# A change to a kernel

A Trainium2 kernel in raw Bass. Each change is traced through the code before it is run; then its result is given, and at the end why.

## The inputs

From the reference program:

~~~python
D_MODEL = 1024
BATCH = 1
SEQ = 512
DEPTH = 2
DEC_BATCH = 8
DEC_SEQ = 16
PAST_LEN = 1024
CHUNK = 64
N_MIXERS = 2
N_ATTN = (DEPTH + 1) // 2
N_GMLP = DEPTH // 2
N_HEADS = 8
HEAD_DIM = D_MODEL // N_HEADS
N_KV_HEADS = 2
ROPE_FRAC_DIV = 4
ROPE_THETA = 500000.0
N_IDX_HEADS = 8
IDX_DIM = 64
TOPK_MAX = 256
Q_BLOCK = 128
O_Q = N_HEADS * HEAD_DIM
O_K = O_Q + N_KV_HEADS * HEAD_DIM
O_V = O_K + N_KV_HEADS * HEAD_DIM
O_QI = O_V + N_IDX_HEADS * IDX_DIM
O_KI = O_QI + IDX_DIM
ATTN_PROJ = O_KI + N_IDX_HEADS
D_GM = D_MODEL
GM_GROUPS = 8
GM_CHUNK = 128
D_FF = 2816
CONV_W = 3
PLE_DIM = 256
EPS = 1e-6
NEG_INF = -1e30
kernel_name = 'hybrid_dsa_gmlp_streaming_step'
_drawn_inputs = setup_inputs
def setup_inputs(seed: int = 0) -> dict:
    key = jax.random.key(seed)
    ks = jax.random.split(key, 32)
    f32 = jnp.float32
    def nrm(k, shape, scale):
        return jax.random.normal(k, shape, f32) * scale
    def gain(k, shape):
        return 1.0 + 0.05 * jax.random.normal(k, shape, f32)
    return {
        'x_prompt': nrm(ks[0], (BATCH, SEQ, D_MODEL), 1.0),
        'x_sample': nrm(ks[1], (DEC_BATCH, DEC_SEQ, D_MODEL), 1.0),
        'cache_k': nrm(ks[2], (N_ATTN, DEC_BATCH, PAST_LEN, N_KV_HEADS, HEAD_DIM), 1.0),
        'cache_v': nrm(ks[3], (N_ATTN, DEC_BATCH, PAST_LEN, N_KV_HEADS, HEAD_DIM), 1.0),
        'cache_kidx': nrm(ks[4], (N_ATTN, DEC_BATCH, PAST_LEN, IDX_DIM), 1.0),
        'state_ffn_conv': nrm(ks[5], (DEPTH, DEC_BATCH, CONV_W - 1, 2 * D_FF), 1.0),
        'p_prompt': nrm(ks[6], (DEPTH, BATCH, SEQ, PLE_DIM), 1.0),
        'p_sample': nrm(ks[7], (DEPTH, DEC_BATCH, DEC_SEQ, PLE_DIM), 1.0),
        'norm_mix': gain(ks[8], (DEPTH, D_MODEL)),
        'attn_w_in': nrm(ks[9], (N_ATTN, D_MODEL, ATTN_PROJ), D_MODEL ** -0.5),
        'attn_q_norm': gain(ks[10], (N_ATTN, HEAD_DIM)),
        'attn_k_norm': gain(ks[11], (N_ATTN, HEAD_DIM)),
        'attn_w_out': nrm(ks[12], (N_ATTN, N_HEADS * HEAD_DIM, D_MODEL), (N_HEADS * HEAD_DIM) ** -0.5),
        'gmlp_w_in': nrm(ks[13], (N_GMLP, D_MODEL, 2 * D_GM), D_MODEL ** -0.5),
        'gmlp_v_norm': gain(ks[14], (N_GMLP, D_GM)),
        'gmlp_w_spatial': nrm(ks[15], (N_GMLP, GM_GROUPS, GM_CHUNK, GM_CHUNK), GM_CHUNK ** -0.5),
        'gmlp_b_spatial': gain(ks[16], (N_GMLP, GM_GROUPS, GM_CHUNK)),
        'gmlp_w_out': nrm(ks[17], (N_GMLP, D_GM, D_MODEL), D_GM ** -0.5),
        'norm_ffn': gain(ks[18], (DEPTH, D_MODEL)),
        'ffn_w_up': nrm(ks[19], (DEPTH, D_MODEL, 2 * D_FF), D_MODEL ** -0.5),
        'ffn_conv_w': nrm(ks[20], (DEPTH, CONV_W, 2 * D_FF), CONV_W ** -0.5),
        'ffn_conv_b': nrm(ks[21], (DEPTH, 2 * D_FF), 0.01),
        'ffn_w_down': nrm(ks[22], (DEPTH, D_FF, D_MODEL), D_FF ** -0.5),
        'norm_ple': gain(ks[23], (DEPTH, D_MODEL)),
        'ple_w_gate': nrm(ks[24], (DEPTH, D_MODEL, D_MODEL), D_MODEL ** -0.5),
        'ple_w_proj': nrm(ks[25], (DEPTH, PLE_DIM, D_MODEL), PLE_DIM ** -0.5),
    }
def setup_inputs(seed=0):
    import zlib
    import numpy as np
    out = dict(_drawn_inputs(seed))
    spreads = {}
    factors = {'attn_q_norm': 6.177, 'ffn_conv_b': 6.374, 'norm_ple': 5.291, 'gmlp_b_spatial': 2.678}
    for name, (base, spread) in spreads.items():
        noise = np.random.default_rng([zlib.crc32(name.encode()), seed]).standard_normal(out[name].shape)
        drawn = base * np.exp(spread * noise) if base else spread * noise
        out[name] = __import__('jax').numpy.asarray(drawn.astype(out[name].dtype))
    for name, factor in factors.items():
        out[name] = (out[name] * factor).astype(out[name].dtype)
    return out
~~~

## The kernel

This version passes the check below. Parts that the changes do not touch are left out, as marked.

~~~python
from contextlib import ExitStack
import concourse.bass as bass
from concourse import mybir
F32, F32R, BF16 = mybir.dt.float32, mybir.dt.float32r, mybir.dt.bfloat16
ACT = mybir.ActivationFunctionType
ALU = mybir.AluOpType
AX = mybir.AxisListType.X
P = 128
D = 1024
KC = D // P
TP, NB, TQ = 512, 8, 16
TS = NB * TQ
T = TP + TS
TT = T // P
PAST = 1024
KEYS = PAST + TQ
H, G, R = 8, 2, 4
HI = 8
DI = 64
# ... lines 20 to 23 left out
WU = 256
CONV_ROOM = 7424
EPS = 1e-6
SCALE = float(P) ** -0.5
NEG = -1e30
# ... lines 29 to 36 stand in the diff
def counts(keys):
    return {k: n + 1 for n, k in enumerate(keys)}
def phases():
    out = [("qkv", [KC] * 9), ("attn_out", [KC] * 4)]
# ... lines 41 to 47 left out
PH = phases()
UNITS = [(name, i, k) for name, ks in PH for i, k in enumerate(ks)]
# ... lines 50 to 58 stand in the diff
for _k, _w in zip(UNITS, WIDTH):
    OFFSET.append(OFFSET[-1] + P * _k[2] * _w)
OPERANDS = ["mix0", "attn", "ffn0", "ple0", "mix1", "gate", "ffn1", "ple1"]
NORMS = ["mix0", "ffn0", "ple0", "mix1", "ffn1", "ple1"]
def bass_hybrid_step(nc, weights, xT_in, pT_in, gains_in, qkgain_in, rope_in, ident_in, onehot_in, qeq_in,
                     keyT_in, val_in, kidxT_in, pastT_in, convw_in, vgain_in, spat_in, spat_s_in, sbias_in,
                     yT_out, k_out, v_out, ki_out, gv_out, conv_out):
    with ExitStack() as ctx:
        def sb(name, shape, dt=F32, stack=ctx):
            return stack.enter_context(nc.sbuf_tensor(name, shape, dt))
        def sem(name):
            return ctx.enter_context(nc.semaphore(name))
        with ExitStack() as ix:
            kidx_b = [sb(f"kidx_b{i}", [P, KEYS], F32, ix) for i in range(2)]
            score_s = sb("score_s", [P, KEYS], F32, ix)
            w_sel = sb("w_sel", [P, 4, 2, 2 * TQ], F32, ix)
            bias_s = sb("bias_s", [P, KEYS], BF16, ix)
            w_rows = sb("w_rows", [P, P], F32, ix)
            relu_last = sb("relu_last", [P, KEYS], F32, ix)
            qeq = sb("qeq", [P, TQ], F32, ix)
            found = sb("found", [P, 8], F32, ix)
            guess = sb("guess", [P, 2], mybir.dt.int32, ix)
        xT = sb("xT", [P, KC, T])
        w_raw = [sb(f"w_raw{i}", [P, KC * WU]) for i in range(2)]
# ... lines 83 to 88 stand in the diff
        inv_rms = sb("inv_rms", [P, T])
        ident = sb("ident", [P, P])
# ... lines 91 to 97 left out
        rcol = sb("rcol", [P, 8, TT])
        warm = sb("warm", [P, 1])
        at = ExitStack()
        qT = sb("qT", [P, H, T], F32, at)
        kT = sb("kT", [P, G, T], F32, at)
        vtok = sb("vtok", [P, TT, G * P], F32, at)
        qiT = sb("qiT", [P, HI // 2, TP], F32, at)
# ... lines 105 to 117 left out
        rope = sb("rope", [P, TT, 48], F32, pj)
        qkgain = sb("qkgain", [P, 2, P], F32, pj)
        hstat = sb("hstat", [P, 3, TT * 2], F32, pj)
        rope_q = sb("rope_q", [P, 4, TT, 16], F32, pj)
        q_scale = sb("q_scale", [P, 1], F32, pj)
        score_p = [None] + [sb(f"score_p{j}", [P, (j + 1) * P], F32, pj) for j in range(1, 4)]
        relu_p = [sb(f"relu_p{i}", [P, TP], F32, pj) for i in range(2)]
        best = sb("best", [P, 4, 8], F32, pj)
        pj.close()
        ad = ExitStack()
        key_b = [sb(f"key_b{i}", [P, G, KEYS], F32, ad) for i in range(KV)]
        val_b = [sb(f"val_b{i}", [P, 9, G * P], F32, ad) for i in range(KV)]
        bias_p = [sb(f"bias_p{j}", [P, (j + 1) * P], BF16, ad) for j in range(4)]
        onehot = sb("onehot", [P, NB * P], BF16, ad)
        probs = [sb(f"probs{i}", [P, KEYS], F32, ad) for i in range(2)]
# ... lines 133 to 140 stand in the diff
            sb("before_proj", [P, 8, T], F32, over)
            proj = sb("proj", [P, KC, T], F32, over)
# ... lines 143 to 149 left out
        w_hi_1 = sb("w_hi_1", [P, KC * WU], F32R)
        w_lo_1 = sb("w_lo_1", [P, KC * WU], F32R)
# ... lines 152 to 172 left out
        def w_hi(u):
            return slots_hi[u >= BASE["attn_out"]][u % 2]
        def w_lo(u):
            return slots_lo[u >= BASE["attn_out"]][u % 2]
        psum = ctx.enter_context(nc.psum_tensor("psum", [P, 8, 512], F32))
        flat = psum[:, :, :].rearrange("p b c -> p (b c)")
        NU = len(UNITS)
        FIRST = {name: BASE[name] for name, _ in PH}
        LAST = {name: BASE[name] + len(ks) - 1 for name, ks in PH}
        by_pool = [KI]
# ... lines 183 to 190 left out
        w_hi_ready, n_w_hi_ready = sem("w_hi_ready"), counts(range(NU))
        s_w0, w0_hi, w0_lo = sem("s_w0"), sem("w0_hi"), sem("w0_lo")
        w_lo_ready, n_w_lo_ready = sem("w_lo_ready"), counts([u for u in range(NU) if u not in by_pool])
        w_lo_pool, n_w_lo_pool = sem("w_lo_pool"), counts(by_pool)
# ... lines 195 to 202 left out
        squared, n_squared = sem("squared"), counts(norm_keys)
# ... lines 204 to 215 left out
        row_sum, n_row_sum = sem("row_sum"), counts(row_norms)
        row_rms, n_row_rms = sem("row_rms"), counts(row_norms)
# ... lines 218 to 225 stand in the diff
        s_kout = sem("s_kout")
        s_vout = sem("s_vout")
        s_kiout = sem("s_kiout")
        idx_s = [(m, c, r) for m in range(NB // 2) for c in range(3) for r in range(2)]
# ... lines 230 to 236 stand in the diff
        s_kidx = [sem("s_kidx0"), sem("s_kidx1")]
        kidx_new, n_kidx_new = sem("kidx_new"), counts(range(NB // 2))
        s_qeq, s_onehot = sem("s_qeq"), sem("s_onehot")
        rope_q_ready, q_scale_ready = sem("rope_q_ready"), sem("q_scale_ready")
        s_xr = sem("s_xr")
        pool_zero, n_pool_zero = sem("pool_zero"), counts(["w_sel"])
        w_rows_ready, n_w_rows_ready = sem("w_rows_ready"), counts([0])
        w_rows_turned, n_w_rows_turned = sem("w_rows_turned"), counts([0])
        w_sel_ready, n_w_sel_ready = sem("w_sel_ready"), counts([0])
# ... lines 246 to 252 left out
        S0, S1 = H, H + NB
# ... lines 254 to 270 left out
        v_sq, n_v_sq = sem("v_sq"), counts(range(TT))
        v_rms, n_v_rms = sem("v_rms"), counts([0])
        v_norm, n_v_norm = sem("v_norm"), counts(range(TT))
# ... lines 274 to 304 left out
        def f32(ap):
            return ap.bitcast(F32)
# ... lines 307 to 310 left out
        def after_projection(eng):
            eng.wait_ge(free_act, n_free_act[LAST["qkv"], 1])
            eng.wait_ge(turned_out, len(n_turned_out))
            eng.wait_ge(s_kout, 32)
        def lower_part(eng, u):
            if u in by_pool:
                eng.wait_ge(w_lo_pool, n_w_lo_pool[u])
# ... lines 318 to 320 left out
        def _(sp):
            def load_unit(u):
# ... lines 323 to 325 left out
                sp.dma_start(w_raw[u % 2][:, 0:n // P],
                             weights[OFFSET[u]:OFFSET[u + 1]].rearrange("(p c) -> p c", p=P)).then_inc(w_loaded[u % 2], 16)
# ... lines 328 to 330 left out
            sp.dma_start(w_raw[0][:, 0:half], first[:, 0:half]).then_inc(s_w0, 16)
            sp.dma_start(xT[:, 1:2, :], xT_in[:, 1:2, :]).then_inc(s_x[1], 16)
            sp.dma_start(w_raw[0][:, half:], first[:, half:]).then_inc(w_loaded[0], 16)
# ... lines 334 to 359 left out
            for b in range(NB):
                if b >= KV:
                    sp.wait_ge(logits, n_logits[S0 + b - KV])
# ... lines 363 to 365 left out
                if b < KV:
                    sp.dma_start(val_b[b][:, 0:8, :], val_in[b]).then_inc(s_val[b], 16)
                    sp.dma_start(val_b[b][0:TQ, 8, :], vtok[TQ * b:TQ * b + TQ, TT - 1, :]).then_inc(s_val[b], 16)
# ... lines 369 to 396 left out
                done = first_ple + 5
            for n in range(KC):
# ... lines 399 to 405 stand in the diff
                if c == 0:
                    pe.wait_ge(s_kidx[m % 2], 32 * (m // 2 + 1))
                    pe.wait_ge(kidx_new, n_kidx_new[m])
                if m or c:
                    pe.wait_ge(relu_s_act, n_relu_s_act[divmod(3 * m + c - 1, 3)])
                    pe.wait_ge(relu_s_dve, n_relu_s_dve[divmod(3 * m + c - 1, 3)])
                for r in range(2):
                    rows = slice(DI * r, DI * r + DI)
                    pe.matmul(psum[:, r, 0:w], qi_two[rows, m, :], kidx_b[m % 2][rows, k0:k0 + w],
                              start=True, stop=True).then_inc(idx_s_ready, 1)
            def sel(m, c, k0, w):
                if m == c == 0:
                    pe.wait_ge(w_sel_ready, n_w_sel_ready[0])
                pe.wait_ge(relu_s_act, n_relu_s_act[m, c])
                pe.wait_ge(relu_s_dve, n_relu_s_dve[m, c])
                for r in range(2):
                    k = m // 2 + 2 * r
                    last = pe.matmul(psum[32 * k:32 * k + 32, 4 + c, 0:w], w_sel[:, k, m % 2, :],
                                     relu_s[m % 2][r][:, k0:k0 + w], start=(m % 2 == 0), stop=(m % 2 == 1))
                if c == 2:
                    last.then_inc(sel_done, 1)
            def head_pair(n):
                if n:
                    pe.wait_ge(relu_p_ready, n_relu_p_ready[2 * n - 1])
                for half in range(2):
                    j, h = idx_p[2 * n + half]
# ... lines 432 to 443 stand in the diff
            after_projection(pe)
            def scores(s):
                kind, a, h = att[s]
                if kind == "p":
                    if S1 <= s < S1 + 3:
                        pe.wait_ge(exp_done, n_exp_done[S1 - 1])
                    elif s >= 3:
# ... lines 451 to 454 left out
                    pe.matmul(psum[:, s % 3, 0:w], ident_b[:, :], bias_p[a][:, :], start=True, stop=False)
                    pe.matmul(psum[:, s % 3, 0:w], qT[:, h, P * a:P * a + P], kT[:, h // R, 0:w],
# ... lines 457 to 507 left out
            def turn_rows(s):
                pe.wait_ge(o_scaled, n_o_scaled[s])
                pe.transpose(psum[:, 6 + s % 2, P:2 * P], o_row[s % 2][:, :], ident[:, :]).then_inc(o_turned, 1)
# ... lines 511 to 521 left out
        def _(pe):
# ... lines 523 to 554 left out
            def product_a(u, hi, lo, ready=None):
# ... lines 556 to 560 left out
                for j, tiles in enumerate((range(4), (4,))):
                    free(u, j)
                    if u == INDEX_AFTER + 1 and j:
                        pe.wait_ge(relu_p_ready, len(n_relu_p_ready))
# ... lines 565 to 625 left out
            def row_stats(norm):
                pe.wait_ge(summed, n_summed[norm, KC - 1])
                for i in range(2):
                    last = pe.matmul(psum[:, 6 + i, 0:T // 2], ones[:, :], square_sum[:, i * T // 2:(i + 1) * T // 2],
                                     start=True, stop=True)
                last.then_inc(row_sum, 1)
            def col_stats(norm):
                pe.wait_ge(summed, n_summed[norm, KC - 1])
                for t in range(TT):
                    last = pe.matmul(psum[:, 5, t:t + 1], square_sum[:, P * t:P * t + P], ones[:, 0:1],
                                     start=True, stop=True)
                last.then_inc(col_sum, 1)
            def turn(i, e):
                if (i, e) not in n_turned:
                    return
                pe.wait_ge(z_done, n_z_done[i])
                before = [k for k in n_turned if k[1] == e and k[0] < i]
# ... lines 643 to 654 stand in the diff
                last.then_inc(turned, 1)
            def extra(u, j):
                name, i, _ = UNITS[u]
                if name == "qkv" and i == j == 0:
                    pe.wait_ge(s_const, 16 * 5)
                    pe.wait_ge(s_const_pool, 2)
                    pe.transpose(psum[:, 5, P:2 * P], qkgain[:, 0, :], ident[:, :])
                    col_stats("mix0")
                if name == "qkv" and i == KI + 1 and j == 0:
                    turn(KI, 0)
# ... lines 665 to 671 stand in the diff
                    col_stats("mix1")
                    row_stats("mix1")
# ... lines 674 to 681 left out
            def mix(n):
# ... lines 683 to 688 left out
                for t in range(TT):
# ... lines 690 to 695 left out
            for i in range(9):
                if i == KI:
                    product_ki(i, a_hi_0, a_lo_0)
# ... lines 699 to 705 stand in the diff
            for l in range(2):
                if l:
# ... lines 708 to 719 left out
                                  (lambda k: pe.wait_ge(h_lo, n_h_lo[l, off_part[q] + k])) if i == 0 else None)
                product_proj(FIRST[f"ple{l}"], l)
# ... lines 722 to 728 stand in the diff
                    if c == 0 and m >= 2:
# ... lines 730 to 742 stand in the diff
            act.activation(score_s[:, :], flat[:, 2048:2048 + KEYS], ACT.Identity, bias=found[:, 0:1]).then_inc(score_taken, 1)
        def attention_act(act, split_hi):
            after_projection(act)
            def turn_out_probs(s):
# ... lines 747 to 750 left out
                if kind == "p":
                    w = a + 1
                    src = psum[:, 3 + s % 3, 0:P * w].rearrange("p (i r) -> p i r", r=P)
# ... lines 754 to 757 left out
            def take_out(s):
                kind, a, h = att[s]
                act.wait_ge(out_ready, n_out_ready[s])
                if kind == "s" and a + KV < NB:
                    b = a + KV
                    act.dma_start(val_b[b % KV][:, 0:8, :], val_in[b]).then_inc(s_val[b % KV], 16)
                    act.dma_start(val_b[b % KV][0:TQ, 8, :], vtok[TQ * b:TQ * b + TQ, TT - 1, :]).then_inc(s_val[b % KV], 16)
                o = psum[:, 6 + s % 2, 0:P]
                act.wait_ge(sum_inverse, n_sum_inverse[s])
                act.activation(o_row[s % 2][:, :], o, ACT.Copy, scale=stat[:, 3, s:s + 1]).then_inc(o_scaled, 1)
# ... lines 768 to 794 left out
        def gated_mlp_act(act, split_hi, root_col, root_row, operand_hi, square_x):
# ... lines 796 to 817 left out
            act.activation(rcol[:, 6, :], rcol[:, 5, :], ACT.Sqrt, bias=eps[:, 0:1], scale=1.0 / D).then_inc(v_rms, 1)
# ... lines 819 to 838 left out
        def _(act):
# ... lines 840 to 842 left out
            def split_hi(u):
# ... lines 844 to 849 left out
                act.activation(w_hi(u)[:, 0:n], w_raw[u % 2][:, 0:n], ACT.Copy).then_inc(w_hi_ready, 1)
# ... lines 851 to 858 left out
            def root_row(norm):
                act.wait_ge(row_sum, n_row_sum[norm])
                act.activation(rms[:, :].rearrange("p (a t) -> p a t", a=2), psum[:, 6:8, 0:T // 2], ACT.Sqrt,
                               bias=eps[:, 0:1], scale=1.0 / D).then_inc(row_rms, 1)
# ... lines 863 to 866 left out
            for n in range(KC):
                act.wait_ge(x_load[n], 16)
                operand_hi("mix0", n, a_hi_0, xT[:, n, :], 0)
                if n == 0:
                    act.wait_ge(s_w0, 16)
                    act.activation(w_hi(0)[:, 0:WU * KC // 2], w_raw[0][:, 0:WU * KC // 2], ACT.Copy).then_inc(w0_hi, 1)
                if n == 1:
                    act.wait_ge(w_loaded[0], 16)
                    act.activation(w_hi(0)[:, WU * KC // 2:], w_raw[0][:, WU * KC // 2:], ACT.Copy)\
                       .then_inc(w_hi_ready, 1)
# ... lines 877 to 893 left out
            def project(i):
# ... lines 895 to 900 left out
                if 2 <= i < V:
                    act.wait_ge(turned, n_turned[i - 2, 0 if i - 2 == KI else 1])
                if i == KI + 2:
                    act.wait_ge(s_kiout, 32)
                if i == KI:
                    act.wait_ge(product, n_product[i, 0])
                    act.activation(halves(z_ki[0:WKI, :]), psum[0:WKI, 0:2, 0:T // 2], ACT.Copy).then_inc(free_act, 1)
                    act.wait_ge(product, n_product[i, 1])
                    for t in range(TT):
                        last = act.activation(dst[:, t, 0:WKI], psum[:, 2, WKI * t:WKI * t + WKI], ACT.Copy,
                                              scale=rcol[:, 4, t:t + 1])
                    last.then_inc(free_act, 1)
                    turn_out(i - 1, 0)
                    turn_out(i - 1, 1)
                    return
                for j, tiles in enumerate((range(4), (4,))):
                    act.wait_ge(product, n_product[i, j])
                    for t in tiles:
                        last = act.activation(dst[:, t, :],
                                              psum[:, 2 * j + t % 4 // 2, WU * (t % 2):WU * (t % 2) + WU],
                                              ACT.Copy, scale=rcol[:, 4, t:t + 1])
# ... lines 922 to 928 stand in the diff
                        act.wait_ge(free_act, n_free_act[i, j])
                        head_squares(i, tiles)
# ... lines 931 to 937 stand in the diff
                        for h in range(2):
                            zh = z[i % 2][:, t, P * h:P * h + P]
                            last = act.activation(zh, zh, ACT.Copy, scale=hstat[:, 2, 2 * t + h:2 * t + h + 1])
                    last.then_inc(head_normed, 1)
            def turn_out(i, e):
                if (i, e) in n_turned:
                    act.wait_ge(turned, n_turned[i, e])
                    src = flat[:, 2048 + 1024 * e:2048 + 1024 * e + T]
                    if Q <= i < KU:
                        h = 2 * (i - Q) + e
                        if h == 0:
                            act.wait_ge(q_scale_ready, 1)
                        act.activation(qT[:, h, 0:TP], src[:, 0:TP], ACT.Copy, scale=q_scale[:, 0:1])
                        last = act.activation(q_smp[:, :, TQ * h:TQ * h + TQ], seqs(src[:, TP:T]), ACT.Copy,
# ... lines 952 to 959 stand in the diff
                            for r in range(2):
                                last = act.activation(qi_two[DI * r:DI * r + DI, :, c:c + TQ],
                                                      src[a:a + DI, TP + 64 * r:TP + 64 * r + 64]
                                                      .rearrange("p (m q) -> p m q", q=TQ), ACT.Copy)
                    else:
                        last = act.activation(kiT[:, :], src, ACT.Copy)
                    last.then_inc(turned_out, 1)
# ... lines 967 to 973 stand in the diff
            for n in range(KC):
# ... lines 975 to 1052 left out
        def search(dve, link, bits):
            for bit in bits:
                if bit == 30:
                    dve.wait_ge(score_taken, n_score_taken[0])
                dve.tensor_scalar(bias_s[:, :], score_s[:, :], f32(guess[:, 0:1]), 0.0, ALU.is_ge, ALU.add,
                                  accum_out=found[:, 1:2]).then_inc(counted, 1)
                dve.wait_ge(counted, n_counted[bit])
                link(dve.tensor_scalar(guess[:, 1:2], found[:, 1:2], TOPK_S - 0.5, float(1 << bit), ALU.is_lt, ALU.mult))
                if bit:
                    link(dve.scalar_tensor_tensor(out=guess[:, 0:1], in0=guess[:, 1:2], scalar=1 << (bit - 1),
                                                  in1=guess[:, 0:1], op0=ALU.bitwise_xor, op1=ALU.bitwise_xor))
# ... lines 1064 to 1078 stand in the diff
                link(dve.tensor_scalar(bias_p[j][:, :], score_p[j][:, :], TAKEN / 2, NEG, ALU.is_gt, ALU.mult))
                dve.memset(bias_p[j][0:64, P * j + 64:P * j + P], NEG).then_inc(bias_ready, 1)
            def inverse_sum(s):
                dve.wait_ge(exp_done, n_exp_done[s])
                dve.reciprocal(stat[:, 3, s:s + 1], stat[:, 2, s:s + 1]).then_inc(sum_inverse, 1)
            def row_max(s):
                if s:
                    inverse_sum(s - 1)
                kind, a, h = att[s]
                src = psum[:, s % 3, 0:P * (a + 1)] if kind == "p" else flat[:, 0:KEYS]
                dve.wait_ge(logits, n_logits[s])
                dve.tensor_reduce(stat[:, 1, s:s + 1], src, AX, ALU.max, negate=True).then_inc(neg_max, 1)
            link(dve.memset(bias_p[0][:, :], 0.0))
            dve.memset(bias_p[0][0:64, 64:P], NEG).then_inc(bias_ready, 1)
            row_max(0)
# ... lines 1094 to 1101 stand in the diff
                for _ in range(2):
                    find([1, 2])
# ... lines 1104 to 1108 left out
            for s in range(S1, NA):
                row_max(s)
# ... lines 1111 to 1121 left out
        def _(dve):
            links = [0]
            def link(ins):
                links[0] += 1
                ins.then_inc(chain, 1)
                dve.wait_ge(chain, links[0])
            def split_lo(u):
                if u >= NU:
                    return
                n = (OFFSET[u + 1] - OFFSET[u]) // P
                dve.wait_ge(w_hi_ready, n_w_hi_ready[u])
                dve.tensor_tensor(w_lo(u)[:, 0:n], w_raw[u % 2][:, 0:n], f32(w_hi(u)[:, 0:n]), ALU.subtract)\
                   .then_inc(w_lo_ready, 1)
            def operand_lo(stage, n, hi, lo, src, gain=None):
                dve.wait_ge(op_hi, n_op_hi[stage, n])
                dve.scalar_tensor_tensor(out=lo[:, n, :], in0=src, scalar=1.0 if gain is None else gains[:, gain, n:n + 1],
                                         in1=f32(hi[:, n, :]), op0=ALU.mult, op1=ALU.subtract).then_inc(op_lo, 1)
            def inverse_col(norm):
                dve.wait_ge(col_sum, n_col_sum[norm])
                dve.tensor_scalar(rcol[:, 0, :], psum[:, 5, 0:TT], 1.0 / D, EPS, ALU.mult, ALU.add).then_inc(col_ms, 1)
# ... lines 1142 to 1146 left out
                dve.tensor_tensor(rcol[:, 4, :], rcol[:, 2, :], rcol[:, 3, :], ALU.mult).then_inc(col_inv, 1)
# ... lines 1148 to 1158 left out
            for n in range(KC):
# ... lines 1160 to 1163 left out
                if n == 0:
                    dve.wait_ge(w0_hi, 1)
                    dve.tensor_tensor(w_lo(0)[:, 0:WU * KC // 2], w_raw[0][:, 0:WU * KC // 2],
                                      f32(w_hi(0)[:, 0:WU * KC // 2]), ALU.subtract).then_inc(w0_lo, 1)
                if n == 1:
# ... lines 1169 to 1175 stand in the diff
                zv = zz[:, :, 0:heads * width].rearrange("p t (h d) -> p t h d", d=width)
                x1, x2 = zv[:, :, :, 0:half], zv[:, :, :, half:2 * half]
                n = heads * half
                tmp = [zs[:, :, m * 64:m * 64 + n].rearrange("p t (h d) -> p t h d", d=half) for m in range(4)]
                cos = rope[:, :, tab:tab + half].unsqueeze(2).broadcast_to([P, TT, heads, half])
                sin = rope[:, :, tab + half:tab + 2 * half].unsqueeze(2).broadcast_to([P, TT, heads, half])
                cos1 = cos2 = cos
                sin1 = sin2 = sin
                if tables is not None:
                    cos1, sin2, cos2, sin1 = [tables[:, m].unsqueeze(2).broadcast_to([P, TT, heads, half]) for m in range(4)]
                dve.tensor_tensor(tmp[0], x1, cos1, ALU.mult)
                dve.tensor_tensor(tmp[1], x2, sin2, ALU.mult)
                dve.tensor_tensor(tmp[2], x2, cos2, ALU.mult)
                link(dve.tensor_tensor(tmp[3], x1, sin1, ALU.mult))
                dve.tensor_tensor(x1, tmp[0], tmp[1], ALU.subtract)
# ... lines 1191 to 1199 left out
            def sum_heads(n):
                j, h = idx_p[n]
                dve.wait_ge(relu_p_ready, n_relu_p_ready[n])
                w = P * (j + 1)
                src, acc, wcol = relu_p[n % 2][:, 0:w], score_p[j][:, :], wi[:, j, h:h + 1]
                if h == 0:
                    ins = dve.tensor_scalar(acc, src, wcol, None, ALU.mult)
                else:
                    dve.wait_ge(summed_heads, n_summed_heads[n - 1])
                    ins = dve.scalar_tensor_tensor(out=acc, in0=src, scalar=wcol, in1=acc, op0=ALU.mult, op1=ALU.add)
                ins.then_inc(summed_heads, 1)
                if h == HI - 1:
                    dve.wait_ge(summed_heads, n_summed_heads[n])
                    link(dve.memset(score_p[j][0:64, P * j + 64:P * j + P], NEG))
            def project(i):
# ... lines 1215 to 1221 left out
                if i == INDEX_AFTER:
                    dve.wait_ge(w_rows_turned, n_w_rows_turned[0])
                    dve.wait_ge(pool_zero, n_pool_zero["w_sel"])
                    for par in range(2):
                        last = dve.tensor_copy(w_sel[:, :, par, TQ * par:TQ * par + TQ],
                                               psum[:, 7, 0:P].rearrange("p (k e q) -> p k e q", e=2, q=TQ)[:, :, par, :])
                    last.then_inc(w_sel_ready, 1)
                left = 31 - sum(sum(BITS[k]) for k in BITS if k < i)
                early, late = BITS.get(i, (0, 0))
                search(dve, link, range(left - 1, left - 1 - early, -1))
                left -= early
                if i == V:
                    return
                if i:
                    dve.wait_ge(z_done, n_z_done[i - 1])
# ... lines 1237 to 1261 stand in the diff
                    link(rotate(zz, 1, DI, 8, 32))
                    dve.tensor_copy(zz[:, :, DI:2 * DI], zz[:, :, 0:DI]).then_inc(z_done, 1)
                    dve.wait_ge(s_qeq, 16)
                    for par in range(2):
                        last = dve.tensor_tensor(w_rows[:, 64 * par:64 * par + 64].rearrange("p (h q) -> p h q", q=TQ),
                                                 qeq[:, :].unsqueeze(1).broadcast_to([P, 4, TQ]),
                                                 wi[:, TT - 1, :].rearrange("p (h e) -> p e h", e=2)[:, par, :].unsqueeze(2).broadcast_to([P, 4, TQ]),
# ... lines 1269 to 1274 stand in the diff
                        if c == 0 and m >= 2:
# ... lines 1276 to 1283 stand in the diff
            for i in range(9):
                project(i)
                if i == INDEX_AFTER:
                    index_dve()
            after_projection(dve)
            attention_dve(dve, link, split_lo, find, mark)
# ... lines 1290 to 1297 left out
            for i in range(4):
                split_lo(FIRST["attn_out"] + i + 1)
# ... lines 1300 to 1303 left out
            for l in range(2):
                if l:
# ... lines 1306 to 1313 left out
                    for t in range(TT):
                        dve.scalar_tensor_tensor(out=v_tok[:, t, :], in0=v_tok[:, t, :], scalar=rcol[:, 7, t:t + 1],
                                                 in1=vgain[:, :], op0=ALU.mult, op1=ALU.mult).then_inc(v_norm, 1)
                    for i in range(4):
                        u = FIRST["gmlp_u"] + i
                        split_lo(u + 1)
                        for j in range(2):
# ... lines 1321 to 1336 left out
                            dve.tensor_tensor(u_act[:, :], u_act[:, :], mixed[:, :], ALU.mult).then_inc(gated, 1)
# ... lines 1338 to 1344 left out
                for q, np_ in enumerate(PARTS):
                    for i in range(np_):
# ... lines 1347 to 1355 left out
                        for j in range(2):
                            dve.wait_ge(product, n_product[u, j])
                            dve.tensor_tensor(halves(ci[j][:, 2:2 + TP]), bank2(j, 256), halves(inv_rms[:, 0:TP]), ALU.mult)
                            dve.tensor_tensor(padded18(ci[j]), seqs(psum[:, 2 * j + 1, 256:384]), seqs(inv_rms[:, TP:T]),
                                              ALU.mult).then_inc(free_dve, 1)
                        for j in range(2):
# ... lines 1362 to 1365 left out
                            dve.scalar_tensor_tensor(out=co[j][:, :], in0=ci[j][:, 0:CW], scalar=convw[:, l, ch, 0:1],
                                                     in1=co[j][:, :], op0=ALU.mult, op1=ALU.add).then_inc(conv_done, 1)
# ... lines 1368 to 1375 left out
                        dve.tensor_tensor(g_lo[:, i, :], hidden[:, :], f32(g_hi[:, i, :]), ALU.subtract).then_inc(h_lo, 1)
# ... lines 1377 to 1418 left out
        def gated_mlp_pool(pool):
            for n in range(KC):
# ... lines 1421 to 1423 left out
                if n == 0:
                    pool.wait_ge(v_norm, len(n_v_norm))
                    pool.dma_start(gv_out, v_tok[:, TT - 1, :]).then_inc(s_gv, 16)
        @block.gpsimd
        def _(pool):
            pool.memset(ones[:, :], 1.0).then_inc(s_const_pool, 1)
            pool.memset(eps[:, :], EPS).then_inc(s_const_pool, 1)
            def add_squares(norm):
                for n in range(KC):
# ... lines 1433 to 1442 left out
                                pool.wait_ge(col_sum, n_col_sum[NORMS[i - 1]])
                        ins = pool.tensor_copy(square_sum[:, :], square[:, k % 2, :])
# ... lines 1445 to 1450 stand in the diff
                pool.tensor_tensor(rope_q[:, m], rope[:, :, tab:tab + 16],
                                   qkgain[:, 0, 16 * half:16 * half + 16].unsqueeze(1).broadcast_to([P, TT, 16]), ALU.mult)\
                    .then_inc(rope_q_ready, 1)
# ... lines 1454 to 1468 stand in the diff
                for r in range(2):
                    rows, c = slice(DI * r, DI * r + DI), TP + TQ * (m + 4 * r)
                    ins = pool.tensor_copy(kidx_b[m % 2][rows, PAST:KEYS], kiT[rows, c:c + TQ])
                ins.then_inc(kidx_new, 1)
            pool.wait_ge(z_done, n_z_done[KU])
            pool.dma_start(k_out[0:TP].rearrange("(t p) c -> p t c", p=P), z[KU % 2][:, 0:4, :]).then_inc(s_kout, 16)
            pool.dma_start(k_out[TP:T], z[KU % 2][:, 4, :]).then_inc(s_kout, 16)
            pool.wait_ge(free_act, n_free_act[V, 1])
# ... lines 1477 to 1479 left out
            for b in range(NB):
                if b >= KV:
                    pool.wait_ge(logits, n_logits[S0 + b - KV])
                pool.tensor_copy(key_b[b % KV][:, :, PAST:KEYS], kT[:, :, TP + TQ * b:TP + TQ * b + TQ]).then_inc(key_new, 1)
# ... lines 1484 to 1576 left out
    data = {
        "weights": weights,
        "xT": chunked(both(a["x_prompt"], a["x_sample"])),
        "pT": np.stack([chunked(both(a["p_prompt"][l], a["p_sample"][l])) for l in range(2)], axis=1),
        "gains": gains.reshape(6, KC, P).transpose(2, 0, 1),
        "qkgain": np.broadcast_to(np.stack([a["attn_q_norm"][0], a["attn_k_norm"][0]])[None], (P, 2, P)),
# ... lines 1583 to 1617 left out
~~~

## The check

Each version is built for the chip and then run in the instruction-level simulator with its race detector on. The run must end, and the outputs must be finite and agree with the reference within bounds. A version can fail by a data race, a semaphore race, a deadlock, NaN or inf, wrong values, a read of memory that it has not written, or a refusal by the build. The simulator fills memory that was never written with NaN and refuses most reads of bytes that still belong to an earlier tile.

## Change 1, to the kernel above

~~~diff
--- before.py
+++ after.py
@@ -29,8 +29,8 @@
 TAKEN = -3e38
 TOPK_P, TOPK_S = 128, 256
 KV = 3
-BITS = {4: (4, 2), 5: (4, 2), 6: (4, 2), 7: (3, 2), 8: (3, 0)}
-LATE_BITS = 5
+BITS = {3: (3, 2), 4: (4, 2), 5: (4, 2), 6: (4, 2), 7: (4, 0), 8: (2, 0)}
+LATE_BITS = 2
 ZQ, ZK, ZV, ZQI, ZKI, ZW, ZEND = 0, 1024, 1280, 1536, 2048, 2112, 2120
 PADW = 2 + TP + NB * (2 + TQ) + 16
 CW = TP + NB * (2 + TQ)
@@ -50,9 +50,9 @@
 BASE = {}
 for _n, (_name, _i, _k) in enumerate(UNITS):
     BASE.setdefault(_name, _n)
-KI, Q, KU, V = 2, 3, 7, 8
-ZSTART = [ZQI, ZQI + WU, ZKI, ZQ, ZQ + WU, ZQ + 2 * WU, ZQ + 3 * WU, ZK, ZV]
-INDEX_AFTER = 3
+QI, KI, Q, KU, V = (0, 2), 1, 3, 7, 8
+ZSTART = [ZQI, ZKI, ZQI + WU, ZQ, ZQ + WU, ZQ + 2 * WU, ZQ + 3 * WU, ZK, ZV]
+INDEX_AFTER = 2
 WKI = ZEND - ZKI
 WIDTH = [D if k == PC else WKI if (name, i) == ("qkv", KI) else WU for name, i, k in UNITS]
 OFFSET = [0]
@@ -83,6 +83,7 @@
         with ExitStack() as ix:
             relu_all = [sb(f"relu_s{i}", [P, KEYS], F32, ix) for i in range(3)] + [relu_last]
             relu_s = [relu_all[0:2], relu_all[2:4]]
+            found_eq, found_rank = relu_all[0:2]
         square = sb("square", [P, 2, T])
         square_sum = sb("square_sum", [P, T])
         rms = sb("rms", [P, T])
@@ -133,8 +134,6 @@
         probsT = [sb(f"probsT{i}", [P, 9, P], F32, ad) for i in range(2)]
         o_row = [sb(f"o_row{i}", [P, P], F32, ad) for i in range(2)]
         stat = sb("stat", [P, 4, 40], F32, ad)
-        found_rank = sb("found_rank", [P, KEYS], F32, ad)
-        found_eq = sb("found_eq", [P, KEYS], F32, ad)
         ad.close()
         at.close()
         with ExitStack() as over:
@@ -218,8 +217,8 @@
         chain = sem("dve_chain")
         head_sum = sem("head_sum")
         head_rms, n_head_rms = sem("head_rms"), counts(range(Q, V))
-        head_inv, n_head_inv = sem("head_inv"), counts(range(Q + 1, V))
-        head_normed, n_head_normed = sem("head_normed"), counts(range(Q + 1, V))
+        head_inv, n_head_inv = sem("head_inv"), counts(range(Q, V))
+        head_normed, n_head_normed = sem("head_normed"), counts(range(Q, V))
         z_done, n_z_done = sem("z_done"), counts(range(V))
         turned, n_turned = sem("turned"), counts([(i, e) for i in range(V) for e in range(1 if i == KI else 2)])
         turned_out, n_turned_out = sem("turned_out"), counts(list(n_turned))
@@ -230,7 +229,8 @@
         idx_s_ready, n_idx_s_ready = sem("idx_s_ready"), counts(idx_s)
         relu_s_act, n_relu_s_act = sem("relu_s_act"), counts([(m, c) for m, c, r in idx_s if r == 0])
         relu_s_dve, n_relu_s_dve = sem("relu_s_dve"), counts([(m, c) for m, c, r in idx_s if r == 1])
-        idx_p = [(j, h) for j in (3, 2, 1) for h in range(HI)]
+        idx_p = [(j, h) for h0 in (0, 4) for j in (3, 2, 1) for h in range(h0, h0 + 4)]
+        PAIRS_AHEAD = 4
         idx_p_ready, n_idx_p_ready = sem("idx_p_ready"), counts(range(len(idx_p)))
         relu_p_ready, n_relu_p_ready = sem("relu_p_ready"), counts(range(len(idx_p)))
         summed_heads, n_summed_heads = sem("summed_heads"), counts(range(len(idx_p)))
@@ -399,7 +399,7 @@
                 sp.wait_ge(x_ready, n_x_ready["out", n])
                 sp.dma_start(yT_out[:, n, :], xT[:, n, :]).then_inc(s_y, 16)
             sp.wait_ge(s_y, 16 * KC)
-        def index_pe(pe):
+        def index_pe(pe, turn):
             pe.wait_ge(free_act, n_free_act[INDEX_AFTER, 1])
             pe.wait_ge(turned_out, n_turned_out[KI, 0])
             def samples(m, c, k0, w):
@@ -432,12 +432,19 @@
                     rows, w = slice(DI * half, DI * half + DI), P * (j + 1)
                     pe.matmul(psum[:, 2 + half, 0:w], qiT[rows, h // 2, P * j:P * j + P],
                               kiT[rows, 0:w], start=True, stop=True).then_inc(idx_p_ready, 1)
+            for n in range(PAIRS_AHEAD):
+                head_pair(n)
+                if n == 1:
+                    turn(INDEX_AFTER, 0)
+                    turn(INDEX_AFTER, 1)
+            pe.wait_ge(turned_out, n_turned_out[INDEX_AFTER, 1])
             for m in range(NB // 2):
                 for c, (k0, w) in enumerate(chunks(KEYS)):
                     samples(m, c, k0, w)
                     if m:
                         sel(m - 1, c, k0, w)
-                    head_pair(3 * m + c)
+                    if c:
+                        head_pair(PAIRS_AHEAD + 2 * m + c - 1)
             for c, (k0, w) in enumerate(chunks(KEYS)):
                 sel(NB // 2 - 1, c, k0, w)
         def attention_pe(pe):
@@ -643,12 +650,12 @@
                 if i == e == 0:
                     pe.wait_ge(col_ms, n_col_ms["mix0"])
                     pe.wait_ge(q_scale_ready, 1)
-                elif i == INDEX_AFTER:
-                    if e:
-                        pe.wait_ge(relu_p_ready, len(n_relu_p_ready))
+                elif i == INDEX_AFTER + 1:
                     pe.wait_ge(score_taken, n_score_taken[0])
                 elif before:
                     pe.wait_ge(turned_out, n_turned_out[before[-1]])
+                if i == INDEX_AFTER and e:
+                    pe.wait_ge(w_sel_ready, n_w_sel_ready[0])
                 for t in range(TT):
                     o = 2048 + 1024 * e + P * t
                     last = pe.transpose(flat[:, o:o + P], z[i % 2][:, t, P * e:P * e + P], ident[:, :])
@@ -665,7 +672,7 @@
                     pe.wait_ge(w_rows_ready, n_w_rows_ready[0])
                     pe.wait_ge(turned_out, n_turned_out[KI - 1, 1])
                     pe.transpose(psum[:, 7, 0:P], w_rows[:, :], ident[:, :]).then_inc(w_rows_turned, 1)
-                elif name == "qkv" and i and i != KI + 1 and j:
+                elif name == "qkv" and i and i not in (KI + 1, INDEX_AFTER + 1) and j == (i < V):
                     turn(i - 1, 0)
                     turn(i - 1, 1)
                 if name == "gmlp_v" and i == 0 and j == 0:
@@ -699,7 +706,7 @@
                 else:
                     product_a(i, a_hi_0, a_lo_0, operand("mix0") if i == 0 else None)
                 if i == INDEX_AFTER:
-                    index_pe(pe)
+                    index_pe(pe, turn)
             attention_pe(pe)
             for i in range(4):
                 product_b(FIRST["attn_out"] + i, a_hi, a_lo, T // 2, operand("attn") if i == 0 else None)
@@ -722,7 +729,20 @@
                 row_stats(f"ple{l}")
                 for i in range(4):
                     product_b(FIRST[f"ple{l}"] + 1 + i, a_hi, a_lo, T // 2, operand(f"ple{l}") if i == 0 else None)
-        def index_act(act, take_scores):
+        def index_act(act, turn_out, take_scores):
+            def relu_pair(i):
+                for n in (2 * i, 2 * i + 1):
+                    act.wait_ge(idx_p_ready, n_idx_p_ready[n])
+                    if n >= 2:
+                        act.wait_ge(summed_heads, n_summed_heads[n - 2])
+                    w_p = P * (idx_p[n][0] + 1)
+                    act.activation(relu_p[n % 2][:, 0:w_p], psum[:, 2 + n % 2, 0:w_p], ACT.Relu, scale=DI ** -0.5)\
+                       .then_inc(relu_p_ready, 1)
+            for i in range(PAIRS_AHEAD):
+                if i == 2:
+                    turn_out(INDEX_AFTER, 0)
+                    turn_out(INDEX_AFTER, 1)
+                relu_pair(i)
             for m in range(NB // 2):
                 for c, (k0, w) in enumerate(chunks(KEYS)):
                     act.wait_ge(idx_s_ready, n_idx_s_ready[m, c, 0])
@@ -730,13 +750,8 @@
                         act.wait_ge(sel_done, n_sel_done[m - 2])
                     act.activation(relu_s[m % 2][0][:, k0:k0 + w], psum[:, 0, 0:w], ACT.Relu,
                                    scale=DI ** -0.5).then_inc(relu_s_act, 1)
-                    for n in (6 * m + 2 * c, 6 * m + 2 * c + 1):
-                        act.wait_ge(idx_p_ready, n_idx_p_ready[n])
-                        if n >= 2:
-                            act.wait_ge(summed_heads, n_summed_heads[n - 2])
-                        w_p = P * (idx_p[n][0] + 1)
-                        act.activation(relu_p[n % 2][:, 0:w_p], psum[:, 2 + n % 2, 0:w_p], ACT.Relu, scale=DI ** -0.5)\
-                           .then_inc(relu_p_ready, 1)
+                    if c:
+                        relu_pair(PAIRS_AHEAD + 2 * m + c - 1)
             take_scores()
         def take_scores_act(act):
             act.wait_ge(score_min, n_score_min[0])
@@ -922,7 +937,7 @@
                     last.then_inc(free_act, 1)
                     if i == KI + 1 and j == 0:
                         turn_out(KI, 0)
-                    if i != KI + 1 and j:
+                    if i not in (KI + 1, INDEX_AFTER + 1) and j == (i < V):
                         turn_out(i - 1, 0)
                         turn_out(i - 1, 1)
                     if Q <= i < V:
@@ -931,7 +946,7 @@
                 if Q <= i < V:
                     act.activation(hstat[:, 1, :], hstat[:, 0, :], ACT.Sqrt, bias=eps[:, 0:1], scale=1.0 / P)\
                        .then_inc(head_rms, 1)
-                if Q < i < V:
+                if Q <= i < V:
                     act.wait_ge(head_sum, heads_summed[0])
                     act.wait_ge(head_inv, n_head_inv[i])
                     for t in range(TT):
@@ -952,8 +967,8 @@
                                               scale=q_scale[:, 0:1])
                     elif i == KU:
                         last = act.activation(kT[:, e, :], src, ACT.Copy)
-                    elif i < KI:
-                        pair = 2 * i + e
+                    elif i in QI:
+                        pair = i + e
                         act.activation(qiT[:, pair, :], src[:, 0:TP], ACT.Copy)
                         for half in range(2):
                             a, c = DI * half, DI * half + TQ * pair
@@ -967,7 +982,7 @@
             for i in range(9):
                 project(i)
                 if i == INDEX_AFTER:
-                    index_act(act, lambda: take_scores_act(act))
+                    index_act(act, turn_out, lambda: take_scores_act(act))
             attention_act(act, split_hi)
             act.wait_ge(out_taken, len(n_out_taken))
             act.wait_ge(s_vout, 32)
@@ -1064,15 +1079,18 @@
                 else:
                     link(dve.tensor_tensor(guess[:, 0:1], guess[:, 0:1], guess[:, 1:2], ALU.bitwise_xor))
         def attention_dve(dve, link, split_lo, find, mark):
-            def hide_samples():
-                last = f32(guess[:, 0:1])
+            last = f32(guess[:, 0:1])
+            def count_above():
                 dve.tensor_scalar(found_eq[:, :], score_s[:, :], last, None, ALU.is_equal)
                 link(dve.tensor_scalar(bias_s[:, :], score_s[:, :], last, 0.0, ALU.is_gt, ALU.add,
                                        accum_out=found[:, 2:3]))
+            def rank_equal():
                 dve.tensor_tensor_scan(found_rank[:, :], found_eq[:, :], found_eq[:, :], 0.0, ALU.add, ALU.bypass)
                 link(dve.tensor_scalar(found[:, 3:4], found[:, 2:3], -1.0, float(TOPK_S), ALU.mult, ALU.add))
+            def take_equal():
                 link(dve.scalar_tensor_tensor(out=found_eq[:, :], in0=found_rank[:, :], scalar=found[:, 3:4],
                                               in1=found_eq[:, :], op0=ALU.is_le, op1=ALU.mult))
+            def hide_samples():
                 link(dve.tensor_tensor(found_eq[:, :], found_eq[:, :], bias_s[:, :], ALU.add))
                 dve.tensor_scalar(bias_s[:, :], found_eq[:, :], 0.5, NEG, ALU.is_lt, ALU.mult).then_inc(bias_ready, 1)
             def hide(j):
@@ -1094,8 +1112,14 @@
             for bit in range(LATE_BITS - 1, -1, -1):
                 search(dve, link, [bit])
                 row_max(LATE_BITS - bit)
+            count_above()
+            row_max(LATE_BITS + 1)
+            rank_equal()
+            row_max(LATE_BITS + 2)
+            take_equal()
+            row_max(LATE_BITS + 3)
             hide_samples()
-            for s in range(LATE_BITS + 1, S0):
+            for s in range(LATE_BITS + 4, S0):
                 row_max(s)
             for s in range(S0, S1):
                 row_max(s)
@@ -1169,7 +1193,6 @@
                     dve.wait_ge(w_hi_ready, n_w_hi_ready[0])
                     dve.tensor_tensor(w_lo(0)[:, WU * KC // 2:], w_raw[0][:, WU * KC // 2:],
                                       f32(w_hi(0)[:, WU * KC // 2:]), ALU.subtract).then_inc(w_lo_ready, 1)
-            split_lo(1)
             add_square(KC - 2)
             add_square(KC - 1)
             def rotate(zz, heads, width, half, tab, tables=None):
@@ -1237,25 +1260,20 @@
                 zz = z[i % 2]
                 if Q <= i:
                     zh = zz[:, :, :].rearrange("p t (h d) -> p (t h) d", d=P)
-                    inverse = hstat[:, 2, :].unsqueeze(2).broadcast_to([P, 2 * TT, P])
                     dve.wait_ge(head_rms, n_head_rms[i])
-                    if i == Q:
-                        link(dve.reciprocal(hstat[:, 2, :], hstat[:, 1, :]))
-                    else:
-                        dve.reciprocal(hstat[:, 2, :], hstat[:, 1, :]).then_inc(head_inv, 1)
-                        search(dve, link, range(left - 1, left - 1 - late, -1))
-                        dve.wait_ge(head_normed, n_head_normed[i])
+                    dve.reciprocal(hstat[:, 2, :], hstat[:, 1, :]).then_inc(head_inv, 1)
+                    search(dve, link, range(left - 1, left - 1 - late, -1))
+                    dve.wait_ge(head_normed, n_head_normed[i])
                     if i == KU:
                         link(dve.tensor_tensor(zh, zh, qkgain[:, 1, :].unsqueeze(1).broadcast_to([P, 2 * TT, P]), ALU.mult))
                         rotate(zz, 2, P, 16, 0).then_inc(z_done, 1)
                         return
                     if i == Q:
-                        link(dve.tensor_tensor(zh, zh, inverse, ALU.mult))
                         dve.wait_ge(rope_q_ready, 4)
                     rotate(zz, 2, P, 16, 0, rope_q).then_inc(z_done, 1)
                     return
                 dve.wait_ge(free_act, n_free_act[i, 1])
-                if i < KI:
+                if i in QI:
                     rotate(zz, 4, DI, 8, 32).then_inc(z_done, 1)
                 else:
                     link(dve.tensor_scalar(wi[:, :, :], zz[:, :, DI:DI + HI], float(HI) ** -0.5, None, ALU.mult))
@@ -1269,6 +1287,8 @@
                                                  ALU.mult)
                     last.then_inc(w_rows_ready, 1)
             def index_dve():
+                for n in range(2 * PAIRS_AHEAD):
+                    sum_heads(n)
                 for m in range(NB // 2):
                     for c, (k0, w) in enumerate(chunks(KEYS)):
                         dve.wait_ge(idx_s_ready, n_idx_s_ready[m, c, 1])
@@ -1276,8 +1296,10 @@
                             dve.wait_ge(sel_done, n_sel_done[m - 2])
                         dve.tensor_scalar(relu_s[m % 2][1][:, k0:k0 + w], psum[:, 1, 0:w],
                                           DI ** -0.5, 0.0, ALU.mult, ALU.max).then_inc(relu_s_dve, 1)
-                        sum_heads(6 * m + 2 * c)
-                        sum_heads(6 * m + 2 * c + 1)
+                        if c:
+                            i = PAIRS_AHEAD + 2 * m + c - 1
+                            sum_heads(2 * i)
+                            sum_heads(2 * i + 1)
                 dve.wait_ge(sel_done, len(n_sel_done))
                 dve.tensor_reduce(found[:, 0:1], flat[:, 2048:2048 + KEYS], AX, ALU.min, negate=True).then_inc(score_min, 1)
                 link(dve.memset(guess[:, 0:1], 1 << 30))
@@ -1445,6 +1467,11 @@
                     else:
                         ins = pool.tensor_tensor(square_sum[:, :], square_sum[:, :], square[:, k % 2, :], ALU.add)
                     ins.then_inc(summed, 1)
+            for u in by_pool:
+                n = (OFFSET[u + 1] - OFFSET[u]) // P
+                pool.wait_ge(w_hi_ready, n_w_hi_ready[u])
+                pool.tensor_tensor(w_lo(u)[:, 0:n], w_raw[u % 2][:, 0:n], f32(w_hi(u)[:, 0:n]), ALU.subtract)\
+                    .then_inc(w_lo_pool, 1)
             pool.wait_ge(s_const, 16 * 4)
             pool.wait_ge(s_gain, 16)
             for m, (tab, half) in enumerate(((0, 0), (16, 1), (0, 1), (16, 0))):
@@ -1454,15 +1481,11 @@
             pool.wait_ge(op_lo, n_op_lo["mix0", KC - 1])
             pool.wait_ge(squared, n_squared["mix0", KC - 1])
             pool.memset(w_sel[:, :, :, :], 0.0).then_inc(pool_zero, 1)
-            for u in by_pool:
-                n = (OFFSET[u + 1] - OFFSET[u]) // P
-                pool.wait_ge(w_hi_ready, n_w_hi_ready[u])
-                pool.tensor_tensor(w_lo(u)[:, 0:n], w_raw[u % 2][:, 0:n], f32(w_hi(u)[:, 0:n]), ALU.subtract)\
-                    .then_inc(w_lo_pool, 1)
             pool.wait_ge(z_done, n_z_done[KI])
             pool.dma_start(ki_out[0:TP].rearrange("(t p) c -> p t c", p=P), z[KI % 2][:, 0:4, 0:DI]).then_inc(s_kiout, 16)
             pool.dma_start(ki_out[TP:T], z[KI % 2][:, 4, 0:DI]).then_inc(s_kiout, 16)
             pool.wait_ge(turned_out, n_turned_out[KI, 0])
+            pool.wait_ge(pool_zero, n_pool_zero["w_sel"])
             for m in range(NB // 2):
                 if m >= 2:
                     pool.wait_ge(idx_s_ready, n_idx_s_ready[m - 2, 2, 1])
~~~

### Trace

1. The hunks.
- `BITS` gains unit 3; `LATE_BITS = 2`.
- Unit order: QI = (0, 2), KI = 1, `INDEX_AFTER = 2`; `ZSTART` follows.
- `found_eq, found_rank` alias `relu_all[0:2]`; their `ad` allocations go.
- `head_inv`, `head_normed` now count units 3..7.
- `idx_p` is reordered by head half; `PAIRS_AHEAD = 4`.
- `index_pe`: four pairs first (banks 2, 3), `turn(2, 0/1)` after pair 1, later pairs only for c > 0.
- `turn`: `score_taken` for unit 3; `w_sel_ready` for (2, 1).
- `extra` and ACT `project`: turn conditions; the turn of unit 7 moves to j = 0.
- `index_act`: `relu_pair`, `turn_out(2, ·)`.
- ACT normalises unit Q; `turn_out` uses `pair = i + e`.
- `hide_samples` is split among `row_max` calls.
- `split_lo(1)` is removed; DVE `project` and `index_dve` follow.
- Pool: the `by_pool` split moves first; a `pool_zero` wait is added.

2. Bit counts. Sums of `BITS`: 5, 6, 6, 6, 4, 2 = 29, plus 2 late = 31. Unit 3 searches 30, 29, 28 then 27, 26; unit 8 searches 3, 2; attention searches 1, 0. `index_dve` (after unit 2) sets `guess` before unit 3, and bit 30 waits on `score_taken`. Consistent.

3. Pair coverage. Pairs 0..3 ahead; then 4 + 2m + c − 1: (0,1) → 4, (0,2) → 5, (3,2) → 11. Twelve pairs, 24 entries, the same formula on PE, ACT and DVE. Pairs 0–1 are j = 3, h 0..3; pairs 2–3 are j = 2, h 0..3; pair 6 is the first with h = 4. Heads 0..3 read `qiT[:, 0:2]`, written by `turn_out(0, ·)`, covered by `turned_out` (1, 0) = 3. Heads 4..7 read pairs 2, 3, covered by `pe.wait_ge(turned_out, n_turned_out[INDEX_AFTER, 1])` = 5, which also covers `qi_two`. In `sum_heads`, h == 0 (n = 0, 4, 8) initialises, h == 7 (n = 15, 19, 23) masks; the n − 1 wait chains the accumulation. n = 4 and 8 write fresh accumulators.

4. Turn coverage. `n_turned`: (0,0)=1, (0,1)=2, (1,0)=3, (2,0)=4, (2,1)=5, (3,0)=6. Unit 2, j = 0: `turn(KI, 0)`. Unit 2's turns come in `index_pe`; unit 3 issues none; unit 4, j = 1 turns unit 3; unit 8, j = 0 turns unit 7. Issue order matches the counts, provided `product_ki` calls `extra(1, 1)`; that body is left out. The `w_rows` transpose condition at line 664 is printed only in part.

5. Deadlock in the index phase? PE: pairs 0, 1, `turn(2,0)` waits `z_done[2]`. DVE `project(2)` waits `w_rows_turned`, `pool_zero`, copies `w_sel`, waits `free_act[2,1]`, rotates, then starts `sum_heads`. ACT `relu_pair(1)` needs `summed_heads` 1, 2, which follow the rotate; no ACT work beyond `project(2)` is needed for it. ACT `turn_out(2, ·)` precedes `relu_pair(2)`; PE issued the turns before pair 2, whose wait `relu_p_ready[3]` ACT gave earlier. No cycle. `w_rows_turned` needs `w_rows_ready` from DVE `project(1)`, which precedes.

6. Banks of the early turns. e = 0 covers flat 2048..2688 (banks 4, 5); e = 1 covers 3072..3712 (banks 6, 7). `turn(2,0)` waits `turned_out` (1,0). `turn(2,1)` writes bank 7 columns 0..128 over the `w_rows` transpose; the added `w_sel_ready` wait follows the DVE copy out of it. `sel` writes banks 4..6 only after `turned_out` = 5. `turn(3, ·)` waits `score_taken`, which follows `score_min`, hence both readers of banks 4..6; bank 7's last reader is `turn_out(2,1)`, already waited for. Banks 2, 3 for pair 0 follow `free_act[2,1]`; product 3, j = 1 waits all of `relu_p_ready`. Closed.

7. Slot reuse of `z`. ACT `project(3)` writes `z[1]` after `turned[1, 0]` and `s_kiout` 32 (KI + 2 = 3). DVE's reads of `z[1]` and `wi` writes precede `z_done[1]`; `w_rows` reads `wi` and `qeq`, not `z[1]`. `project(4)` writes `z[0]` after `turned[2,1]`. Unit 7 turning at unit 8, j = 0: `turn(7, 0)` waits `z_done[7]` and `turned_out[6,0]`; ACT takes it out after j = 0 of unit 8. Whether unit V's `dst` is `vtok` is left out.

8. `hstat` for unit Q. ACT waits `head_inv[3]` = 1, scales, increments `head_normed`; DVE's late bits 27, 26 need only `score_taken`, given before ACT `project(3)`. The earlier `head_sum` wait covers the squares' read of `zh`. Counts start at 3 on both sides.

9. The alias. `found_eq`, `found_rank` are `relu_all[0:2]`, whose stack `ix` closes at once, so `square`, `square_sum`, `rms`, `inv_rms` lie over the same bytes: 3 × 4160 = 12480 against 5120 + 2560 × 3 = 12800. `found_eq` covers 0..4160, `found_rank` 4160..8320: `square`, `square_sum`, the start of `rms`. Earlier users: PE `sel` reads, covered by DVE's wait on all `sel_done`; ACT's relu writes, covered through `sel`. Later writers: first the squares of norm "ffn0", each after its chunk of the attention output projection. The chain from DVE's last read of `found_eq` (`bias_ready`) runs through the sample logits and attention output; `found_rank`'s last read is linked before it. The waits of the sample `scores` are left out; `bias_s` must be waited there. Ownership: DVE first writes both under the `relu_s` names, whole range, before reading. Later `square` is written before `add_squares` reads it, `square_sum` by `tensor_copy`. `rms` and `inv_rms` were already overlapped by `relu_all[2]`; no new clobber of `inv_rms`.

10. Split `hide_samples`. `count_above`: the `found_eq` write is followed by a linked instruction; the scan in `rank_equal` likewise; DVE queues are FIFO and the `chain` increments count in order. `row_max` calls: 0, 1, 2, 3, 4, 5, then 6, 7 up to S0 = 8. Each once, in order.

11. Removal of `split_lo(1)`. Unit 1 is now `by_pool`; `n_w_lo_ready` skips 1, so the removal keeps counts right if DVE splits unit 2 next; lines 1215–1221 are left out. Pool's split waits `w_hi_ready[1]` = 2 at the head of its program; ACT reaches `split_hi(1)` somewhere in left-out lines. If that point needed `rope_q_ready` or `pool_zero`, a cycle would form; the printed ACT lines wait on neither. `w_raw[1]` reload by unit 3 depends on the left-out `load_unit` waits. `w_lo(1)` width is 8 × 72 = 576 columns, within the slot.

12. Early `kidx_b`/`w_sel`. The memset of `w_sel` follows `op_lo` and `squared` for "mix0"; the `kidx_b` loads now also follow `pool_zero`. The first relu write over `square_sum` (m = 0, bytes 4160..8320, DVE) follows `z_done[2]`, hence `col_inv` and `col_sum`, so the PE read of `square_sum` is done. With the split no longer between the memset and the loads, the added wait orders them.

13. Weighing. No printed line gives a certain fault. The riskiest new access is `turn(2, 1)` writing bank 7 over the `w_rows` transpose, closed by `pe.wait_ge(w_sel_ready, n_w_sel_ready[0])`; next is the alias over `square`, closed by the `sel_done` wait and `bias_ready`. Many deciding lines are left out, so a race or deadlock stays possible, but the forecast is a pass.

Verdict before the run: it passes the check (chance of passing: 62 in 100).

### Result

The version passed the check. It also gave the right result on a Trainium2 chip.

## Why change 1 passed

A near version failed with a data race:

~~~text
RaceCondition: Serialization hazard (Pool instruction with Q7 core 4 writing SBUF partitions 64-79 then Pool instruction with Q7 core 0 writing SBUF partitions 64-79): the earlier instruction is Pool instruction #13 and engine Pool is only synchronized with Pool instructions through #12 when the current instruction issues; two Q7 cores both reading, or both writing, the same 16 SBUF partitions at the same time can corrupt data and hang the Pool engine (seen on trn2 hardware). Make the Pool engine wait for the earlier instruction's completion before it issues the current one.
Earlier instruction:
[cut]
~~~

From that version to this one:

~~~diff
--- before.py
+++ after.py
@@ -1486,5 +1486,5 @@
             pool.dma_start(ki_out[TP:T], z[KI % 2][:, 4, 0:DI]).then_inc(s_kiout, 16)
             pool.wait_ge(turned_out, n_turned_out[KI, 0])
-            pool.wait_ge(rope_q_ready, 4)
+            pool.wait_ge(pool_zero, n_pool_zero["w_sel"])
             for m in range(NB // 2):
                 if m >= 2:
~~~

The narrowest place is Pool's own queue. `pool.memset(w_sel[:, :, :, :], 0.0)` writes all 128 partitions. The next Pool compute instructions are the copies into `kidx_b[m % 2][rows, PAST:KEYS]`, where r = 1 writes partitions 64..127.

Before the change, the `by_pool` split stood after the memset. The wait on `turned_out` for `(KI, 0)` then likely covered both, since unit KI's product needs `w_lo_pool`. The change moves the split to the front, so that wait no longer reaches the memset. `pool.wait_ge(pool_zero, n_pool_zero["w_sel"])` restores the order.

The near version waited on `rope_q_ready` 4 instead, one Pool compute instruction short. This fits "only synchronized with Pool instructions through #12" with #13 outstanding: #13 is the memset (core 4), since a wait on the memset alone removes the fault, and the later instruction likely the r = 1 copy (core 0).

The rule comes from the message: two Q7 cores must not write the same 16 partitions at once, here although `w_sel` and `kidx_b` are different buffers. The Trainium skill, "GPSIMD Engine Reference", says consecutive Pool instructions are no barrier between cores. No chip run of the near version is shown.

The trace in hindsight. Step 12 decided it: it saw that the split left its place after the memset and that the added `pool_zero` wait restores the order. It did not name the Q7 rule, and step 13 ranked `turn(2, 1)` as the riskiest access instead.

Step 12 is false in "the `kidx_b` loads now also follow `pool_zero`": what follows that wait are two `pool.tensor_copy` instructions per m, from `kiT` into `kidx_b[m % 2][rows, PAST:KEYS]`; the loads counted by `s_kidx` are not printed.

Step 4 is false in saying that the condition of the `w_rows` transpose is printed only in part: `if name == "qkv" and i == KI + 1 and j == 0:` is printed in full, line 664 is its `turn(KI, 0)`, and the transpose follows in the same block.

Steps 4, 7, 9 and 11 rested on left-out lines (`product_ki`, unit V's `dst`, the sample `scores` waits, `split_hi(1)`, `load_unit`). The run ended with no race, deadlock or stale read, which settles those doubts for the check.

To carry over. When a Pool instruction is moved in a raw Bass program, recheck which Pool instruction each later cross-engine wait still covers. A Pool compute write that starts at partition 64 after a 128-partition Pool compute write needs a wait that covers that write's completion, or an explicit drain, even when the buffers differ.
